# A change to a kernel

A Trainium2 kernel in raw Bass for eight cores. Each change is traced through the code before it is run; then its result is given, and at the end why.

## The reference

~~~python
import math
import jax, jax.numpy as jnp
from jax import lax
import numpy as np
D_MODEL = 2048
BATCH = 8
SEQ = 2048
DEPTH = 1
D_ATT = D_MODEL // 2
ATT_HEAD_DIM = 128
N_ATT_HEADS = D_ATT // ATT_HEAD_DIM
Q_BLOCK = 128
D_SSD = D_MODEL
SSD_HEAD_DIM = 64
N_SSD_HEADS = D_SSD // SSD_HEAD_DIM
SSD_GROUPS = 8
D_STATE = 128
CONV_K = 4
CHUNK = 128
D_XBC = D_SSD + 2 * SSD_GROUPS * D_STATE
D_MIX = D_ATT + D_SSD
PROJ_SIZES = (D_ATT, D_ATT, D_ATT, N_ATT_HEADS, D_ATT, D_SSD, D_XBC, N_SSD_HEADS)
D_PROJ = sum(PROJ_SIZES)
NORM_EPS = 1e-5
kernel_name = "fox_ssd_parallel_heads_deepnorm"
def _split_points(sizes):
    pts, acc = [], 0
    for s in sizes[:-1]:
        acc += s
        pts.append(acc)
    return pts
def layer_norm(v, g, b):
    vf = v.astype(jnp.float32)
    mu = jnp.mean(vf, axis=-1, keepdims=True)
    var = jnp.mean(jnp.square(vf - mu), axis=-1, keepdims=True)
    out = (vf - mu) * lax.rsqrt(var + NORM_EPS) * g.astype(jnp.float32) + b.astype(jnp.float32)
    return out.astype(v.dtype)
def fox_attention(q, k, v, log_f):
    b, l, h, d = q.shape
    nb = l // Q_BLOCK
    scale = 1.0 / math.sqrt(d)
    F = jnp.cumsum(log_f.astype(jnp.float32), axis=1)
    Fk = F.transpose(0, 2, 1)
    kf = k.astype(jnp.float32)
    vf = v.astype(jnp.float32)
    qb = q.astype(jnp.float32).reshape(b, nb, Q_BLOCK, h, d).transpose(1, 0, 2, 3, 4)
    Fq = Fk.reshape(b, h, nb, Q_BLOCK).transpose(2, 0, 1, 3)
    q_pos = jnp.arange(l).reshape(nb, Q_BLOCK)
    k_pos = jnp.arange(l)
    def block(args):
        qi, Fi, pos = args
        s = jnp.einsum('bqhd,bkhd->bhqk', qi, kf) * scale
        s = s + (Fi[..., :, None] - Fk[..., None, :])
        s = jnp.where(pos[:, None] >= k_pos[None, :], s, -jnp.inf)
        p = jax.nn.softmax(s, axis=-1)
        return jnp.einsum('bhqk,bkhd->bqhd', p, vf)
    out = lax.map(block, (qb, Fq, q_pos))
    return out.transpose(1, 0, 2, 3, 4).reshape(b, l, h * d)
def causal_depthwise_conv(u, w, bias):
    c = u.shape[-1]
    out = lax.conv_general_dilated(
        u, w[:, None, :].astype(u.dtype), window_strides=(1,), padding=[(CONV_K - 1, 0)],
        dimension_numbers=('NWC', 'WIO', 'NWC'), feature_group_count=c)
    return out + bias
def ssd_chunked(xs, dt, A, Bm, Cm):
    b, l, H, P = xs.shape
    G, N = Bm.shape[2], Bm.shape[3]
    r = H // G
    c = l // CHUNK
    X = xs.astype(jnp.float32).reshape(b, c, CHUNK, G, r, P)
    dtc = dt.reshape(b, c, CHUNK, G, r)
    Bc = Bm.astype(jnp.float32).reshape(b, c, CHUNK, G, N)
    Cc = Cm.astype(jnp.float32).reshape(b, c, CHUNK, G, N)
    a_cs = jnp.cumsum(dtc * A.reshape(G, r), axis=2)
    Xdt = X * dtc[..., None]
    a_t = a_cs.transpose(0, 1, 3, 4, 2)
    seg = a_t[..., :, None] - a_t[..., None, :]
    causal = jnp.tril(jnp.ones((CHUNK, CHUNK), dtype=bool))
    decay = jnp.exp(jnp.where(causal, seg, -jnp.inf))
    cb = jnp.einsum('bclgn,bcsgn->bcgls', Cc, Bc)
    m = cb[:, :, :, None] * decay
    y_diag = jnp.einsum('bcgrls,bcsgrp->bclgrp', m, Xdt)
    decay_end = jnp.exp(a_cs[:, :, -1:] - a_cs)
    states = jnp.einsum('bclgn,bclgr,bclgrp->bcgrpn', Bc, decay_end, Xdt)
    chunk_decay = jnp.exp(a_cs[:, :, -1])
    def step(carry, inp):
        st, dec = inp
        return carry * dec[..., None, None] + st, carry
    init = jnp.zeros((b, G, r, P, N), jnp.float32)
    _, prev = lax.scan(step, init, (states.transpose(1, 0, 2, 3, 4, 5), chunk_decay.transpose(1, 0, 2, 3)))
    prev = prev.transpose(1, 0, 2, 3, 4, 5)
    y_off = jnp.einsum('bclgn,bcgrpn,bclgr->bclgrp', Cc, prev, jnp.exp(a_cs))
    return (y_diag + y_off).reshape(b, l, H, P)
def gated_group_rmsnorm(y, z, w):
    b, l, d = y.shape
    u = (y.astype(jnp.float32) * jax.nn.silu(z.astype(jnp.float32))).reshape(b, l, SSD_GROUPS, d // SSD_GROUPS)
    u = u * lax.rsqrt(jnp.mean(jnp.square(u), axis=-1, keepdims=True) + NORM_EPS)
    return u.reshape(b, l, d) * w.astype(jnp.float32)
def hybrid_mixer(x, w_in, b_forget, conv_w, conv_b, dt_bias, a_log, d_skip, ssd_norm_w, w_out):
    b, l, _ = x.shape
    proj = x @ w_in
    q, k, v, f_logit, z_att, z_ssd, xbc, dt_raw = jnp.split(proj, _split_points(PROJ_SIZES), axis=-1)
    log_f = jax.nn.log_sigmoid(f_logit.astype(jnp.float32) + b_forget.astype(jnp.float32))
    att = fox_attention(q.reshape(b, l, N_ATT_HEADS, ATT_HEAD_DIM),
                        k.reshape(b, l, N_ATT_HEADS, ATT_HEAD_DIM),
                        v.reshape(b, l, N_ATT_HEADS, ATT_HEAD_DIM), log_f)
    att = att * jax.nn.silu(z_att.astype(jnp.float32))
    xbc = jax.nn.silu(causal_depthwise_conv(xbc, conv_w, conv_b))
    xs, Bm, Cm = jnp.split(xbc, [D_SSD, D_SSD + SSD_GROUPS * D_STATE], axis=-1)
    xs = xs.reshape(b, l, N_SSD_HEADS, SSD_HEAD_DIM)
    dt = jax.nn.softplus(dt_raw.astype(jnp.float32) + dt_bias.astype(jnp.float32))
    A = -jnp.exp(a_log.astype(jnp.float32))
    y = ssd_chunked(xs, dt, A, Bm.reshape(b, l, SSD_GROUPS, D_STATE), Cm.reshape(b, l, SSD_GROUPS, D_STATE))
    y = y + d_skip.astype(jnp.float32)[:, None] * xs.astype(jnp.float32)
    y = gated_group_rmsnorm(y.reshape(b, l, D_SSD), z_ssd, ssd_norm_w)
    mixed = jnp.concatenate([att, y], axis=-1).astype(x.dtype)
    return mixed @ w_out
def setup_inputs(seed: int = 0) -> dict:
    key = jax.random.key(seed)
    ks = jax.random.split(key, 12)
    beta = (8.0 * DEPTH) ** -0.25
    x = jax.random.normal(ks[0], (BATCH, SEQ, D_MODEL), jnp.float32)
    w_in = jax.random.normal(ks[1], (DEPTH, D_MODEL, D_PROJ), jnp.float32) * D_MODEL ** -0.5
    b_forget = 2.0 + 0.5 * jax.random.normal(ks[2], (DEPTH, N_ATT_HEADS), jnp.float32)
    conv_w = jax.random.normal(ks[3], (DEPTH, CONV_K, D_XBC), jnp.float32) * CONV_K ** -0.5
    conv_b = 0.02 * jax.random.normal(ks[4], (DEPTH, D_XBC), jnp.float32)
    dt0 = jnp.exp(jax.random.uniform(ks[5], (DEPTH, N_SSD_HEADS), jnp.float32,
                                     math.log(1e-3), math.log(1e-1)))
    dt_bias = dt0 + jnp.log(-jnp.expm1(-dt0))
    a_log = jnp.log(jax.random.uniform(ks[6], (DEPTH, N_SSD_HEADS), jnp.float32, 1.0, 16.0))
    d_skip = 1.0 + 0.1 * jax.random.normal(ks[7], (DEPTH, N_SSD_HEADS), jnp.float32)
    ssd_norm_w = 1.0 + 0.1 * jax.random.normal(ks[8], (DEPTH, D_SSD), jnp.float32)
    w_out = jax.random.normal(ks[9], (DEPTH, D_MIX, D_MODEL), jnp.float32) * (D_MIX ** -0.5) * beta
    ln_g = 1.0 + 0.1 * jax.random.normal(ks[10], (DEPTH, D_MODEL), jnp.float32)
    ln_b = 0.02 * jax.random.normal(ks[11], (DEPTH, D_MODEL), jnp.float32)
    return {"x": x, "w_in": w_in, "b_forget": b_forget, "conv_w": conv_w, "conv_b": conv_b,
            "dt_bias": dt_bias, "a_log": a_log, "d_skip": d_skip, "ssd_norm_w": ssd_norm_w,
            "w_out": w_out, "ln_g": ln_g, "ln_b": ln_b}
def reference(x, w_in, b_forget, conv_w, conv_b, dt_bias, a_log, d_skip, ssd_norm_w, w_out, ln_g, ln_b):
    alpha = (2.0 * DEPTH) ** 0.25
    for i in range(DEPTH):
        h = hybrid_mixer(x, w_in[i], b_forget[i], conv_w[i], conv_b[i], dt_bias[i], a_log[i],
                         d_skip[i], ssd_norm_w[i], w_out[i])
        x = layer_norm(alpha * x + h.astype(x.dtype), ln_g[i], ln_b[i])
    return x
~~~

## The kernel

This version passes the check below. Parts that the changes do not touch are left out, as marked.

~~~python
import math
import numpy as np
import ml_dtypes
import concourse.bass as bass
import concourse.mybir as mybir
from concourse.bass_utils import run_bass_kernel_spmd
F32 = mybir.dt.float32
BF16 = mybir.dt.bfloat16
I32 = mybir.dt.int32
AF = mybir.ActivationFunctionType
ALU = mybir.AluOpType
L = 2048
# ... lines 13 to 19 left out
ENGS = ("pe", "act", "dve", "pool", "sp")
# ... lines 21 to 27 left out
class Prog:
# ... lines 29 to 40 left out
    def _collect(self, eng, reads, writes):
# ... lines 42 to 53 left out
        for b in reads:
# ... lines 55 to 68 left out
    def _mark(self, tok, reads, writes):
        for b in reads:
# ... lines 71 to 75 left out
    def op(self, eng, fn, reads=(), writes=(), signal=True):
        self._sem(eng)
        ex = [b for b in reads if b.excl and b not in writes]
        if ex:
            writes = list(writes) + ex
        waits = self._collect(eng, reads, writes)
# ... lines 82 to 87 left out
        self._mark(tok, reads, writes)
# ... lines 89 to 91 left out
    def dma(self, eng, pairs, key, reads=(), writes=(), **kw):
        key = "d:" + key
        self._sem(key)
        waits = self._collect(eng, reads, writes)
        for i, (o, a) in enumerate(pairs):
            def fn(e, o=o, a=a):
                return e.dma_start(out=o, in_=a, **kw)
            self.ops[eng].append((waits if i == 0 else {}, fn, (key, 16)))
        self.cnt[key] += 16 * len(pairs)
        tok = (key, self.cnt[key])
        self.snap[tok] = dict(self.known[eng])
        self._mark(tok, reads, writes)
        self.nwaits += len(waits)
        return tok
# ... lines 106 to 117 left out
    def emit(self):
        nc = self.nc
        from contextlib import ExitStack
        with ExitStack() as st:
# ... lines 122 to 140 left out
            block.sync(run("sp"))
def inherit(news, olds):
    for n in news:
        for o in olds:
            for k, v in list(o.r.items()) + ([o.w] if o.w else []):
                if n.r.get(k, 0) < v:
                    n.r[k] = v
# ... lines 148 to 157 left out
    def alloc(self, shape, dtype, name="t"):
        esz = 2 if dtype == BF16 else 4
        nbytes = int(np.prod(shape[1:])) * esz
        off = (self.cur + 31) // 32 * 32
        self.offs[name] = off
        assert off + nbytes <= self.top, "SBUF overflow %s need %d at %d top %d" % (name, nbytes, off, self.top)
        self.cur = off + nbytes
        self.peak = max(self.peak, self.cur)
        self.n += 1
        return self.nc.alloc_sbuf_tensor_at("%s_%s%d" % (name, self.tag, self.n), list(shape), dtype, offset=off)
# ... lines 168 to 200 left out
CP_FIELDS = [("ident", 128), ("mask4", 512), ("ones", 512), ("selAneg", 1024),
             ("sel127", 128), ("prm3", 3), ("dskip", 32), ("normw", 2048), ("lng", 2048),
# ... lines 203 to 221 left out
def make_cpack(b_forget, conv_w, conv_b, dt_bias, a_log, d_skip, ssd_norm_w, ln_g, ln_b):
    offs, tot = cp_layout()
    cp = np.zeros((128, tot), np.float32)
    def put(name, arr):
        o, w = offs[name]
        cp[:, o:o + w] = arr
# ... lines 228 to 250 left out
    put("normw", np.tile(ssd_norm_w[None, :], (128, 1)))
# ... lines 252 to 257 left out
    return cp
# ... lines 259 to 270 left out
def build_program(dbg=False, phases=3):
# ... lines 272 to 281 left out
    mixs = nc.dram_tensor("mixs", [16, 128, 24, 128], BF16, kind="ExternalOutput" if dbg else "Internal").ap()
    b_mix = [[] for _ in range(16)]
    cbs_d = nc.dram_tensor("cbs_d", [2, 8, 512], BF16, kind="Internal").ap()
    b_cbsd = Buf("cbs_d")
    wob = nc.dram_tensor("wob", [128, 24, D], BF16, kind="Internal").ap()
    b_wob = [Buf("wob%d" % i) for i in range(24)]
    acs_d = nc.dram_tensor("acs_d", [8, 16, 4, 128], F32, kind="Internal").ap()
    b_acsd = Buf("acs_d")
# ... lines 290 to 293 left out
    def cp(name, a=0, b=None):
        o, w = coffs[name]
        if b is None:
            b = w
        return cpack[:, o + a:o + b]
    def MM(outap, lhsT, rhs, start, stop, reads, writes, signal=None):
        if signal is None:
            signal = stop
        return p.op("pe", lambda e: e.matmul(outap, lhsT, rhs, start=start, stop=stop), reads, writes, signal)
    def TR(outap, in_, ident, reads, writes, signal=True):
        return p.op("pe", lambda e: e.transpose(outap, in_, ident), reads, writes, signal)
    def ACT(outap, in_, func, reads, writes, bias=None, scale=1.0, accum=None):
# ... lines 306 to 312 left out
        return p.op("act", fn, reads, writes)
    def TT(eng, outap, in0, in1, op, reads, writes):
        return p.op(eng, lambda e: e.tensor_tensor(out=outap, in0=in0, in1=in1, op=op), reads, writes)
    def TS(eng, outap, in0, s1, s2, op0, op1, reads, writes):
# ... lines 317 to 320 left out
        return p.op(eng, fn, reads, writes)
    def STT(eng, outap, in0, scalar, in1, op0, op1, reads, writes):
        return p.op(eng, lambda e: e.scalar_tensor_tensor(out=outap, in0=in0, scalar=scalar, in1=in1,
                                                          op0=op0, op1=op1), reads, writes)
    def CPY(eng, outap, in_, reads, writes):
        if eng == "act":
            return p.op("act", lambda e: e.copy(out=outap, in_=in_), reads, writes)
        return p.op(eng, lambda e: e.tensor_copy(out=outap, in_=in_), reads, writes)
# ... lines 329 to 337 left out
    mask4_bf = mem.alloc([128, 512], BF16, "mask4")
# ... lines 339 to 342 left out
    b_const = Buf("const")
# ... lines 344 to 356 left out
    def SILU2(outap, psum_ap, reads, writes, in_view=None, tt_view=None):
        k = tti[0] % 2
        tti[0] += 1
        ACT(ttb[k][:, :], psum_ap, AF.Tanh, reads, [b_tt[k]], scale=0.5)
        tv = ttb[k][:, :] if tt_view is None else tt_view(ttb[k][:, :])
        pv = psum_ap if in_view is None else in_view(psum_ap)
        STT("dve", outap, tv, 1.0, pv, ALU.add, ALU.mult, [b_tt[k]] + list(reads), writes)
    p.dma("pool", [(ident_bf[:, :], cp("ident")), (mask4_bf[:, :], cp("mask4")), (ones_bf[:, :], cp("ones")),
                   ], "constbf", writes=[b_const])
    p.dma("sp", [(ident_f[:, :], cp("ident")), (ones_f[:, :], cp("ones", 0, 128)), (prm[:, 0:3], cp("prm3")),
                 (dskip[:, :], cp("dskip"))], "constf", writes=[b_const, b_prm])
    slab_i = [0]
    def load_slab(name):
# ... lines 370 to 374 left out
        p.dma("pool", [(dst, src)], "slab%d" % i, writes=[b_slab[i]])
# ... lines 376 to 379 left out
    for kc in range(16):
        p.dma("pool", [(xT_bf[:, :, kc, :], xTv[:, kc, :].rearrange("p (q w) -> p q w", q=4))], "xT%d" % kc,
# ... lines 382 to 392 left out
    b_q = [Buf("q%d" % i) for i in range(3)]; b_k = [Buf("k%d" % i) for i in range(3)]
# ... lines 394 to 400 left out
    def load_vz(hp):
        o, W = woffs["vz%d" % hp]
        src = wpack[:, o:o + 16 * W].rearrange("p (kc w) -> p kc w", w=W)
        p.dma("pool", [(vz_slab[:, :, :], src)], "vz", writes=[b_vz])
    def load_qk(h):
        o, W = woffs["qk%d" % h]
        src = wpack[:, o:o + 16 * W].rearrange("p (kc w) -> p kc w", w=W)
        p.dma("pool", [(slabs[h % 2][:, :, :], src)], "slab%d" % (h % 2), writes=[b_slab[h % 2]])
    def gen_vz(hp):
        vs = hp % 2
        for t in range(16):
# ... lines 412 to 421 left out
            STT("dve", gz[vs][:, t, :], ttb[k][:, 0:256], 1.0, banks[bk][:, 256:512], ALU.add, ALU.mult,
                [b_tt[k], bkb[bk]], [b_gz[vs]])
            yield
    def gen_qk(h):
        slab, bs = slabs[h % 2], b_slab[h % 2]
        hs = h % 3
        for j in range(2):
            for g4 in range(4):
# ... lines 430 to 435 left out
                if j == 0:
                    ACT(qT[hs][:, g4 * 512:(g4 + 1) * 512], banks[bk][:, :], AF.Copy, [bkb[bk]], [b_q[hs]],
                        scale=SCALE)
                else:
                    CPY("dve", kT[hs][:, g4 * 512:(g4 + 1) * 512], banks[bk][:, :], [bkb[bk]], [b_k[hs]])
# ... lines 441 to 459 left out
    p.dma("sp", [(s127[:, :], cp("sel127"))], "s127", writes=[b_s127])
    p.op("dve", lambda e: e.memset(vp[0][:, :, :, 128:130], 2.0), [], [b_vp[0]])
    load_vz(0)
    p.dma("pool", [(selA_bf[:, :, :].rearrange("p a b -> p (a b)"), cp("selAneg"))], "selA", writes=[b_const])
# ... lines 464 to 467 left out
    p.dma("sp", [(cbg_f[:, :], cpack[0:8, coffs["convbg"][0]:coffs["convbg"][0] + 512])], "cbg", writes=[b_cbg])
    CPY("dve", cbg_h[:, :], cbg_f[:, :], [b_cbg], [b_cbg])
    TT("dve", cbg_l[:, :], cbg_f[:, :], cbg_h[:, :], ALU.subtract, [b_cbg], [b_cbg])
    p.dma("sp", [(cbs_d[0], cbg_h[:, :]), (cbs_d[1], cbg_l[:, :])], "cbsd", reads=[b_cbg], writes=[b_cbsd])
    TS("dve", prm[:, 3:4], prm[:, 0:1], -1.0, None, ALU.mult, None, [b_const], [b_prm])
    ACT(prm[:, 5:6], prm[:, 2:3], AF.Exp, [b_prm], [b_prm])
    TS("dve", prm[:, 4:5], prm[:, 5:6], -1.0, None, ALU.mult, None, [b_prm], [b_prm])
    def split3(src, bsrc, dst, bdst):
        CPY("dve", dst[:, :], src[:, :], [bsrc], [bdst])
        TT("dve", r1[:, :], src[:, :], dst[:, :], ALU.subtract, [bsrc, bdst], [b_r1])
        CPY("dve", dst[32:64, :], r1[32:64, :], [b_r1], [bdst])
        CPY("dve", tmpb[64:96, :], r1[64:96, :], [b_r1], [b_tmpb])
        TT("dve", r1[64:96, :], r1[64:96, :], tmpb[64:96, :], ALU.subtract, [b_r1, b_tmpb], [b_r1])
# ... lines 481 to 502 left out
    p.op("dve", lambda e: e.tensor_tensor_scan(out=Gf[:, :], data0=ones_f[:, 0:1].to_broadcast([128, L]),
                                               data1=Gf[:, :], initial=0.0, op0=ALU.mult, op1=ALU.add),
         [b_G, b_const], [b_G])
# ... lines 506 to 508 left out
    for c in range(16):
        p.op("dve", lambda e, c=c: e.tensor_tensor_scan(
            out=acsT[:, c * 128:(c + 1) * 128], data0=ones_f[:, 0:1].to_broadcast([128, 128]),
            data1=dtA[:, c * 128:(c + 1) * 128], initial=0.0, op0=ALU.mult, op1=ALU.add), [b_dtA, b_const], [b_acs])
    p.dma("sp", [(acs_d[g].rearrange("c h l -> h c l"),
                  acsT[4 * g:4 * g + 4, :].rearrange("h (c l) -> h c l", c=16)) for g in range(8)],
          "acsd", reads=[b_acs], writes=[b_acsd])
    if phases >= 1:
        for _ in gen_vz(0):
            pass
        load_vz(1)
    for t in range(16):
        TR(banks[2][:, t * 8:(t + 1) * 8], Gf[0:8, t * 128:(t + 1) * 128], ident_f[0:8, 0:8],
           [b_G, b_const], [bkb[2]], signal=(t == 15))
    for (src, bsrc, bk) in ((dtT, b_dtT, 3), (acsT, b_acs, 4), (dtA, b_dtA, 5)):
        for c in range(16):
            TR(banks[bk][:, c * 32:(c + 1) * 32], src[0:32, c * 128:(c + 1) * 128], ident_f[0:32, 0:32],
               [bsrc, b_const], [bkb[bk]], signal=(c == 15))
# ... lines 527 to 531 left out
    for g in range(1, 4):
        TT("dve", G_off[:, g - 1, 0:4 * g, :], G_tok[:, 0:4 * g, :],
           g_r[:, g - 1, :].unsqueeze(1).to_broadcast([128, 4 * g, 8]), ALU.subtract,
           [b_Gtok, b_dG], [b_Gtok])
        TT("dve", dG[:, 4 * g - 4:4 * g, :], G_tok[:, 4 * g:4 * g + 4, :],
           g_r[:, g - 1, :].unsqueeze(1).to_broadcast([128, 4, 8]), ALU.subtract,
# ... lines 538 to 543 left out
    for c in range(16):
        MM(banks[6][:, c * 32:(c + 1) * 32], ones_f[:, :], dtA_tok[:, c, :], c == 0, c == 15,
           [b_atok, b_const], [bkb[6]])
    ACT(fl(cd_bc), banks[6][:, :], AF.Exp, [bkb[6]], [b_ssdc])
    ACT(fl(ea_tok), fl(a_tok), AF.Exp, [b_atok], [b_ssdc])
    TT("dve", fl(dtde), banks[6][:, :], fl(a_tok), ALU.subtract, [bkb[6], b_atok], [b_ssdc])
    ACT(fl(dtde), fl(dtde), AF.Exp, [b_ssdc], [b_ssdc])
    TT("dve", fl(dtde), fl(dtde), fl(dt_tok), ALU.mult, [b_ssdc], [b_ssdc])
    for tbl in (dt_tok, dtde, ea_tok):
        TS("dve", fl(tbl), fl(tbl), 0.5, None, ALU.mult, None, [b_ssdc], [b_ssdc])
    TS("dve", dskip[:, :], dskip[:, :], 0.5, None, ALU.mult, None, [b_const], [b_const])
    TS("dve", fl(nb_tok), fl(dt_tok), 1e-18, None, ALU.max, None, [b_ssdc], [b_ssdc])
    ACT(fl(nb_tok), fl(nb_tok), AF.Ln, [b_ssdc], [b_ssdc])
    TT("dve", fl(nb_tok), fl(nb_tok), fl(a_tok), ALU.subtract, [b_ssdc, b_atok], [b_ssdc])
    if phases >= 1:
        for _ in gen_qk(0):
            pass
# ... lines 561 to 564 left out
    if phases >= 1:
# ... lines 566 to 578 left out
        inherit(b_q[1:] + b_k[1:] + b_gz[1:] + b_vp[1:] + b_P + b_acc + b_rv + b_atg + b_att, m1_bufs)
        for _ in gen_qk(1):
            pass
# ... lines 582 to 584 left out
        in_att = [False]
        offs_of.update(att_offs)
        o = offs_of
        RA = Mem(nc, o["Fst"], o["gz0"])
        RB = Mem(nc, o["gz0"], o["vz_slab"])
        RC = Mem(nc, o["vz_slab"], m1)
        RD1 = Mem(nc, m1, o["qT2"])
        RE = Mem(nc, o["qT2"], o["gz1"])
        RD2 = Mem(nc, o["gz1"], mem.top)
        for r_ in (RA, RB, RC, RD1, RE, RD2):
            r_.offs = offs_of
            r_.tag = "r"
        for i in (2, 3):
            slabs.append(RC.alloc([128, 16, 256], BF16, "slab%d" % i))
            b_slab.append(Buf("slab%d" % i))
        uT = RB.alloc([128, 4, 515], BF16, "uT")
        dg = [RB.alloc([128, 16, 128], BF16, "dg0"), RD1.alloc([128, 16, 128], BF16, "dg1")]
        cbst = [RB.alloc([128, 512], BF16, "cbst0"), RD1.alloc([128, 512], BF16, "cbst1")]
        BT = [RB.alloc([128, 512], BF16, "BT%d" % i) for i in range(2)]
        CT = [RB.alloc([128, 512], BF16, "CT%d" % i) for i in range(2)]
# ... lines 605 to 620 stand in the diff
        uf = [RD2.alloc([128, 256], F32, "uf%d" % i) for i in range(6)]
        cb_bf = [RA.alloc([128, 128], BF16, "cb_bf%d" % i) for i in range(2)]
        dec_bf = [RA.alloc([128, 512], BF16, "dec%d" % i) for i in range(2)]
        MT_bf = [RA.alloc([128, 512], BF16, "MT%d" % i) for i in range(2)]
        Xdd = [RA.alloc([128, 256], BF16, "Xdd%d" % i) for i in range(2)]
        xd = [RA.alloc([128, 256], F32, "xd%d" % i) for i in range(2)]
        t1 = [RA.alloc([128, 256], F32, "t1%d" % i) for i in range(2)]
        t2 = [RA.alloc([128, 256], F32, "t2%d" % i) for i in range(2)]
        carry = RA.alloc([128, 256], F32, "carry")
        prev_bf = RA.alloc([128, 256], BF16, "prev_bf")
        b_nmr = Buf("nmr")
        def bufs(n, k):
            return [Buf("%s%d" % (n, i)) for i in range(k)]
# ... lines 634 to 640 stand in the diff
        b_junk = Buf("junk")
        def load_seq(k):
            g, kind = k // 3, k % 3
            if g > 7:
                return
            o, W = woffs[("bc%d", "xs%d", "z%d")[kind] % g]
            src = wpack[:, o:o + 16 * W].rearrange("p (kc w) -> p kc w", w=W)
            p.dma("pool", [(slabs[k % 4][:, :, :], src)], "slab%d" % (k % 4), writes=[b_slab[k % 4]])
        def load_dg(g):
            if g < 8:
                p.dma("pool", [(dg[g % 2][:, :, :].rearrange("p a b -> p (a b)"), convdg[g])], "dg%d" % (g % 2),
                      writes=[b_dg[g % 2]])
        def load_small(g):
            if g < 8:
                p.dma("sp", [(cbst[g % 2][0:2, :], cbs_d[:, g, :])], "cbst%d" % (g % 2), reads=[b_cbsd],
                      writes=[b_cbst[g % 2]])
                p.dma("sp", [(normw[g % 2][:, :], cp("normw", g * 256, (g + 1) * 256))], "normw%d" % (g % 2),
                      writes=[b_normw[g % 2]])
        def load_w(kb0, kb1):
            for kb in range(kb0, kb1):
                dst = w_bf[:, kb, :] if kb < 16 else w_ex[:, kb - 16, :]
                wr = [b_w[kb]] + (b_xT[kb // 4] if kb < 16 else [])
# ... lines 663 to 674 stand in the diff
            return ap2d.rearrange("p (a b) -> p a b", a=4)
        abank = [0]
        A_BANKS = [2, 3, 6, 7]
        pending = []
        def nextA():
            if in_att[0]:
                return nextP()
            abank[0] += 1
            return A_BANKS[abank[0] % len(A_BANKS)]
        def gen_A(Q):
            g, q = Q // 4, Q % 4
            s, par = g % 2, Q % 2
            if q == 0:
                p.op("dve", lambda e: e.memset(uT[:, :, 0:3], 0.0), [], b_uT)
            else:
                CPY("dve", uT[:, :, 0:3], uT[:, :, 512:515], [], b_uT)
            if q == 0 and g > 0:
                pending.append(lambda: load_seq(3 * g + 3))
            sbc, sxs, sz = 3 * g, 3 * g + 1, 3 * g + 2
            def proj(j):
# ... lines 695 to 704 left out
            def conv_fm(j):
# ... lines 706 to 710 left out
                MM(banks[bk][:, :], cbst[s][:, j * 128:(j + 1) * 128], ones_bf[:, :], False, True,
                   [b_cbst[s], b_const], [bkb[bk]])
                SILU2(dst[:, :], banks[bk][:, :], [bkb[bk]], [bd])
                yield 1.1
            def conv_tok(j):
                bk = nextA()
                MM(banks[bk][:, :].rearrange("p (a b) -> p a b", a=4), ones_bf[:, 0:128],
                   cbst[s][:, j * 128:(j + 1) * 128].unsqueeze(1).to_broadcast([128, 4, 128]), True, False,
                   [b_const, b_cbst[s]], [bkb[bk]], signal=False)
# ... lines 720 to 728 left out
            def tr_B():
                bk = nextA()
                bv = banks[bk].bitcast(BF16)
                for cc in range(4):
                    TR(bv[:, cc * 128:(cc + 1) * 128], BT[par][:, cc * 128:(cc + 1) * 128], ident_bf[:, :],
                       [b_BT[par], b_const], [bkb[bk]], signal=(cc == 3))
# ... lines 735 to 753 left out
                pending.append(lambda: load_seq(3 * g + 4))
            yield from conv_fm(2)
            yield from proj(0)
            yield from conv_fm(3)
            yield from proj(1)
            if q == 3:
                pending.append(lambda: load_seq(3 * g + 5))
            yield from tr_B()
            yield from conv_tok(0)
            yield from conv_tok(1)
            yield -1
            yield from z_unit(0)
            yield from z_unit(1)
            if g == 7:
                if q < 3:
                    pending.append(lambda: load_w(4 * q, 4 * q + 4))
                else:
                    load_w(12, 16)
        def idx(n):
            g, c = n // 16, n % 16
            return g, c, (n // 4) % 2, n % 4, n % 2
# ... lines 775 to 781 stand in the diff
                ACT(dec_bf[i2][:, hl * 128:(hl + 1) * 128], abc[i3][:, hl * 128:(hl + 1) * 128], AF.Exp,
                    [b_abc[i3], b_ssdc], [b_dec[i2]], bias=nb_tok[:, c, 4 * g + hl:4 * g + hl + 1])
        def front_mid(n):
            g, c, par, cq, i2 = idx(n)
            hs4 = slice(4 * g, 4 * g + 4)
            TT("dve", MT_bf[i2][:, :].rearrange("p (a b) -> p a b", a=4),
               dec_bf[i2][:, :].rearrange("p (a b) -> p a b", a=4),
               cb_bf[i2][:, :].unsqueeze(1).to_broadcast([128, 4, 128]), ALU.mult,
               [b_dec[i2], b_cb[i2]], [b_MT[i2]])
            TT("pool", v4(Xdd[i2][:, :]), v4(xs_tok[par][:, cq, :]), bc4(dtde[:, c, hs4]), ALU.mult,
               [b_xs[par], b_ssdc], [b_Xdd[i2]])
            TT("pool", v4(xd[i2][:, :]), v4(xs_tok[par][:, cq, :]), bc4(dskip[:, hs4]), ALU.mult,
               [b_xs[par], b_const], [b_xd[i2]])
        def back_pe(n):
            g, c, par, cq, i2 = idx(n)
            ck = slice(cq * 128, (cq + 1) * 128)
            for hl in range(4):
                MM(banks[1][:, hl * 64:(hl + 1) * 64], MT_bf[i2][:, hl * 128:(hl + 1) * 128],
                   xs_tok[par][:, cq, hl * 64:(hl + 1) * 64], hl == 0, hl == 3 and c == 0,
                   [b_MT[i2], b_xs[par]], [bkb[1]], signal=(hl == 3 and c == 0))
            if c < 15:
                MM(banks[5][:, 0:256], B_tok[par][:, cq, :], Xdd[i2][:, :], True, True,
                   [b_Btok[par], b_Xdd[i2]], [bkb[5]])
            if c > 0:
                MM(banks[1][:, 256:512], CT[par][:, ck], prev_bf[:, :], False, True,
                   [b_CT[par], b_prev], [bkb[1]])
        def back_ew(n):
            g, c, par, cq, i2 = idx(n)
            hs4 = slice(4 * g, 4 * g + 4)
            if 0 < c < 15:
                TT("dve", v4(carry[:, :]), v4(carry[:, :]), bc4(cd_bc[:, c, hs4]), ALU.mult, [b_ssdc], [b_carry])
            if c == 0:
                TS("dve", carry[:, :], banks[5][:, 0:256], 0.5, None, ALU.mult, None, [bkb[5]], [b_carry])
            elif c < 15:
                STT("dve", carry[:, :], banks[5][:, 0:256], 0.5, carry[:, :], ALU.mult, ALU.add,
                    [bkb[5]], [b_carry])
            if c < 15:
                CPY("act", prev_bf[:, :], carry[:, :], [b_carry], [b_prev])
            if c > 0:
                TT("dve", v4(t1[i2][:, :]), v4(banks[1][:, 256:512]), bc4(ea_tok[:, c, hs4]), ALU.mult,
                   [bkb[1], b_ssdc], [b_t1[i2]])
                TT("dve", t2[i2][:, :], t1[i2][:, :], banks[1][:, 0:256], ALU.add,
                   [b_t1[i2], bkb[1]], [b_t2[i2]])
                TT("pool", t2[i2][:, :], t2[i2][:, :], xd[i2][:, :], ALU.add, [b_xd[i2]], [b_t2[i2]])
            else:
                TT("dve", t2[i2][:, :], xd[i2][:, :], banks[1][:, 0:256], ALU.add,
                   [b_xd[i2], bkb[1]], [b_t2[i2]])
            TT("pool", uf[n % 6][:, :], t2[i2][:, :], gz_tok[par][:, cq, :], ALU.mult, [b_t2[i2], b_gzt[par]],
               [b_uf[n % 6]])
        def post_sq(n):
            i2, i8 = n % 2, n % 8
            ACT(junk[:, :], uf[n % 6][:, :], AF.Square, [b_uf[n % 6]], [b_junk, b_ss[i8]], scale=1.0 / 16.0,
                accum=ss[:, i8:i8 + 1])
        def post_rs(n0, k):
            i8 = n0 % 8
            x, y, w = ss[:, i8:i8 + k], rstd[:, i8:i8 + k], nrw[:, 0:k]
            bs, br = b_ss[i8:i8 + k], b_rstd[i8:i8 + k]
            TS("dve", x, x, 4.0 * EPS, None, ALU.add, None, [], bs)
            TS("dve", y.bitcast(I32), x.bitcast(I32), 1, None, ALU.logical_shift_right, None, bs, br)
            TS("dve", y.bitcast(I32), y.bitcast(I32), -1.0, 1597463007.0, ALU.mult, ALU.add, [], br)
            for _ in range(3):
                STT("dve", w, y, -0.5, y, ALU.mult, ALU.mult, br, [b_nrw])
                STT("dve", w, w, 1.0, x, ALU.mult, ALU.mult, bs, [b_nrw])
                STT("dve", y, w, 1.5, y, ALU.add, ALU.mult, [b_nrw], br)
        def post_yn(n):
            g, c, par, cq, i2 = idx(n)
            i8 = n % 8
            STT("dve", yn_bf[i2][:, :], uf[n % 6][:, :], rstd[:, i8:i8 + 1], normw[g % 2][:, :], ALU.mult, ALU.mult,
                [b_uf[n % 6], b_rstd[i8], b_normw[g % 2]], [b_yn[i2]])
        def post_tr(n):
            g, c, par, cq, i2 = idx(n)
            xbv = banks[4].bitcast(BF16)
            for j in range(2):
                TR(xbv[:, j * 128:(j + 1) * 128], yn_bf[i2][:, j * 128:(j + 1) * 128], ident_bf[:, :],
                   [b_yn[i2], b_const], [bkb[4]], signal=(j == 1))
            CPY("act" if n % 2 else "dve", ysm[i2][:, :, :].rearrange("p a b -> p (a b)"), xbv[:, 0:256],
                [bkb[4]], [b_ysm[i2]])
            bm = Buf("mix")
            mix_toks.append(p.dma("sp", [(mixs[c, :, 8 + 2 * g:10 + 2 * g, :], ysm[i2][:, :, :])],
                                  "ysm%d" % i2, reads=[b_ysm[i2]], writes=[bm]))
            b_mix[c].append(bm)
# ... lines 863 to 875 left out
        ssd_bufs = (b_cbst + b_BT + b_CT + b_Btok + b_xs + b_gzt + b_abc + b_cb + b_dec
                    + b_MT + b_Xdd + b_xd + b_t1 + b_t2 + [b_carry, b_prev])
# ... lines 878 to 881 left out
        early_b = b_uT + b_dg[0:1] + b_cbst[0:1] + b_BT + b_CT + b_Btok + b_xs + b_gzt
        mb = [at("slab0", [128, 24, 128], BF16, "mb0"), at("slab2", [128, 24, 128], BF16, "mb1")]
        xt = [at("slab1", [128, D], F32, "xt0"), at("slab3", [128, D], F32, "xt1")]
        b_mb = bufs("mb", 3); b_xt = bufs("xt", 3)
        inherit([b_mb[0]], [b_slab[0]]); inherit([b_mb[1]], [b_slab[2]])
        lng = at("uT", [128, D], F32, "lng")
        b_lng = Buf("lng"); b_lnb = Buf("lnb"); b_st = bufs("st", 2); b_mv = bufs("mv", 2); b_sc2 = bufs("sc2", 2)
        late = {}
        def alloc_late():
# ... lines 891 to 893 left out
            inherit([b_lnb, b_xt[2], b_mb[2]], ssd_bufs)
        def load_mb(t):
            if t < 16:
                p.dma("sp", [(mb[t % 3][:, :, :].rearrange("p k t -> p (k t)"), mixs[t].rearrange("p k t -> p (k t)"))],
                      "mb%d" % (t % 3), reads=b_mix[t], writes=[b_mb[t % 3]])
        def load_x(t):
            if t < 16:
                p.dma("sp", [(xt[t % 3][:, :], x_tok[t * 128:(t + 1) * 128, :])], "xt%d" % (t % 3),
                      writes=[b_xt[t % 3]])
        def wv(kb, n):
            return w_bf[:, kb, n * 512:(n + 1) * 512] if kb < 16 else w_ex[:, kb - 16, n * 512:(n + 1) * 512]
        def gen_out():
            for t in range(16):
                ms = t % 3
                r = xt[ms] if ms < len(xt) else None
                if t == 0:
                    inherit([b_xt[0]], [b_slab[1]]); inherit([b_xt[1]], [b_slab[3]])
                    inherit([b_lng], b_uT + b_dg[0:1])
                    load_x(0)
                    p.dma("sp", [(lng[:, :], cp("lng"))], "lng", writes=[b_lng])
# ... lines 914 to 917 left out
                def mm(n, kb, start, stop):
                    MM(banks[bk4[n]][:, :], mb[ms][:, kb, :], wv(kb, n), start, stop, [b_mb[ms], b_w[kb]],
                       [bkb[bk4[n]]])
                def evac(n):
                    rr = xt[ms][:, n * 512:(n + 1) * 512]
                    STT("dve", rr, rr, ALPHA, banks[bk4[n]][:, :], ALU.mult, ALU.add, [bkb[bk4[n]]], [b_xt[ms]])
                    p.op("dve", lambda e, n=n, rr=rr, sc=sc: e.bn_stats(out=st6[sc][:, n, :], in_=rr), [b_xt[ms]], [b_st[sc]])
# ... lines 925 to 935 left out
                        yield 0.9
                else:
                    for n in range(4):
                        for kb in range(24):
                            mm(n, kb, kb == 0, kb == 23)
                            if kb % 6 == 5 and kb < 23:
                                yield 1.3
                        evac(n)
                        yield 1.3
                if t == 0:
                    while "lnb" not in late:
                        yield 0.0
                    p.dma("sp", [(late["lnb"][:, :], cp("lnb"))], "lnb", writes=[b_lnb])
                load_mb(t + 2)
                load_x(t + 2)
                r = xt[ms]
                p.op("dve", lambda e, sc=sc: e.bn_aggr(out=mv[sc][:, :], in_=st6[sc][:, :, :].rearrange("p a b -> p (a b)")),
                     [b_st[sc]], [b_mv[sc]])
                TS("dve", sc2[sc][:, 0:1], mv[sc][:, 1:2], EPS, None, ALU.add, None, [b_mv[sc]], [b_sc2[sc]])
                ACT(sc2[sc][:, 0:1], sc2[sc][:, 0:1], AF.Sqrt, [b_sc2[sc]], [b_sc2[sc]])
# ... lines 956 to 964 stand in the diff
                        STT("dve", r[:, cs], r[:, cs], sc2[sc][:, 0:1], late["lnb"][:, cs], ALU.mult, ALU.add,
                            [b_sc2[sc], b_lnb], [b_pc[i]])
                    else:
                        TS("dve", nmr[:, 0:1], mv[sc][:, 0:1], sc2[sc][:, 0:1], -1.0, ALU.mult, ALU.mult,
                           [b_mv[sc], b_sc2[sc]], [b_nmr])
                        ACT(r[:, cs], r[:, cs], AF.Identity, [b_nmr, b_sc2[sc], b_xt[ms]], [b_pc[i]],
                            bias=nmr[:, 0:1], scale=sc2[sc][:, 0:1])
                        TT("pool", r[:, cs], r[:, cs], lng[:, cs], ALU.mult, [b_lng], [b_pc[i]])
                        TT("pool", r[:, cs], r[:, cs], late["lnb"][:, cs], ALU.add, [b_lnb], [b_pc[i]])
                    out_toks.append(p.dma("sp", [(out[t * 128:(t + 1) * 128, cs], r[:, cs])], "rr%d%d" % (ms, i),
                                          reads=[b_pc[i]]))
                inherit([b_xt[ms]], b_pc)
        steps = [(h, g, kb) for h in range(8) for g in range(4) for kb in range(4 * g + 4)]
        trq = []
        def S_mm(i):
            h, g, kb = steps[i]
            hs = h % 3
            sb = 2 + (i % 2)
            j = kb - 4 * g
            c0 = j * 128 if j > 0 else 0
# ... lines 985 to 987 left out
            MM(banks[sb][:, c0:512], kT[hs][:, kb * 128:(kb + 1) * 128], qT[hs][:, q0:q0 + n],
               True, not diag, [b_k[hs], b_q[hs]], [bkb[sb]], signal=not diag)
            if diag:
                MM(banks[sb][:, c0:512], selA_bf[:, h, :], Fst[:, q0:q0 + n],
                   False, False, [b_const, b_F], [bkb[sb]], signal=False)
                MM(banks[sb][:, c0:c0 + 128], ident_bf[:, :], mask4_bf[:, 0:128],
                   False, True, [b_const], [bkb[sb]], signal=True)
# ... lines 995 to 1019 left out
        def O_fin(h, g):
            s = g % 2
            vs, hl = (h // 2) % 2, h % 2
            for hf in range(2):
                dst = acc[s][:, 2 * hf:2 * hf + 2, 0:129]
                src = banks[6 + hf][:, :].rearrange("p (a b) -> p a b", a=2)[:, :, 0:129]
                if g > 0:
                    TT("dve", dst, src, dst, ALU.add, [bkb[6 + hf], b_acc[s]], [b_acc[s]])
# ... lines 1028 to 1034 left out
        def O_tr(h, g):
# ... lines 1036 to 1039 left out
            for qb in range(4):
                TR(bv[:, qb * 128:(qb + 1) * 128], atg[s][:, qb, :], ident_bf[:, :], [b_atg[s], b_const], [bkb[bk]],
                   signal=(qb == 3))
            CPY("act", attst[a3][:, :], bv[:, 0:512], [bkb[bk]], [b_att[a3]])
            bm = Buf("mix")
            mix_toks.append(p.dma("sp", [(mixs[4 * g:4 * g + 4, :, h, :].rearrange("t p w -> p t w"),
                                          attst[a3][:, :].rearrange("p (t w) -> p t w", t=4))], "att%d" % a3,
                                  reads=[b_att[a3]], writes=[bm]))
            for t in range(4 * g, 4 * g + 4):
                b_mix[t].append(bm)
        gen = None
        done = 0
        in_att[0] = True
        A_COST = 26.8
        S_mm(0)
        for i, (h, g, kb) in enumerate(steps):
            i_pair = i % 80
            if i_pair == 0:
                hp = h // 2
                gen = gen_pair(hp + 1) if hp < 3 else None
                done = 0
# ... lines 1061 to 1073 stand in the diff
                    state.update(gen=gen_A(0), spent=0.0)
            if i % 10 == 0 and i < 240:
                kb_ = i // 10
                p.dma("pool", [(wob[:, kb_, :], w_v[:, kb_, :])], "wob%d" % kb_, writes=[b_wob[kb_]])
            if i >= 240 and i % 80 in (8, 24, 56):
                load_seq({8: 1, 24: 2, 56: 3}[i % 80])
            E_act(i)
            if i_pair == 79 and gen is not None:
                for _ in gen:
                    pass
            if i + 1 < len(steps):
                S_mm(i + 1)
            if hp == 3 and i_pair >= 12:
                run_A(A_COST * (i_pair - 11) / 66)
            if gen is not None:
                while done < (i_pair + 1) * 128 // 80:
                    done += 1
                    next(gen, None)
            PV_mm(i)
            if kb == 4 * g - 1:
                O_off(h, g)
            if kb == 4 * g + 3:
                O_fin(h, g)
                trq.append((i + 3, h, g))
            if trq and trq[0][0] <= i:
                _, h2, g2 = trq.pop(0)
                O_tr(h2, g2)
        for _, h2, g2 in trq:
            O_tr(h2, g2)
# ... lines 1103 to 1115 stand in the diff
                if Q + 1 < 32:
                    state.update(gen=gen_A(Q + 1), spent=0.0, mark=False)
                elif phases >= 3:
                    state.update(gen=gen_out(), spent=0.0, mark=True)
            if n == 128:
                alloc_late()
                A_BANKS.extend([0, 5])
            if n % 16 == 6 and n < 112:
                load_dg(n // 16 + 1)
                load_small(n // 16 + 1)
                if n // 16 == 6:
                    load_w(16, 24)
            if n == 118 and phases >= 3:
                load_mb(0)
            jobs = pending[:]
            del pending[:]
            base = state["spent"] if n > 124 else A_COST * cq / 4
            if n < 128:
                back_pe(n)
                if n + 1 < 128:
# ... lines 1136 to 1155 stand in the diff
        for job in pending:
            job()
        A_BANKS.extend([1, 4])
        run_A(1e9)
    p.wait_all("sp", out_toks + mix_toks)
    p.emit()
    return nc, p, mem
_CACHE = {}
def kernel(x, w_in, b_forget, conv_w, conv_b, dt_bias, a_log, d_skip, ssd_norm_w, w_out, ln_g, ln_b):
    x = np.asarray(x, np.float32)
    wpack = make_wpack(np.asarray(w_in, np.float32)[0])
    cpack = make_cpack(np.asarray(b_forget, np.float32)[0], np.asarray(conv_w, np.float32)[0],
                       np.asarray(conv_b, np.float32)[0], np.asarray(dt_bias, np.float32)[0],
                       np.asarray(a_log, np.float32)[0], np.asarray(d_skip, np.float32)[0],
                       np.asarray(ssd_norm_w, np.float32)[0], np.asarray(ln_g, np.float32)[0],
                       np.asarray(ln_b, np.float32)[0])
    wo = np.ascontiguousarray(np.asarray(w_out, np.float32)[0])
    cdg = make_convdg(np.asarray(conv_w, np.float32)[0])
    nc, _, _ = build_program()
    in_maps = []
    for b in range(NCORES):
        in_maps.append({"x_tok": np.ascontiguousarray(x[b]), "xT": np.ascontiguousarray(x[b].T),
# ... lines 1178 to 1180 left out
~~~

## The check

Each version is built for the chip and then run in the instruction-level simulator with its race detector on. The run must end, and the outputs must be finite and agree with the reference within bounds. A version can fail by a data race, a semaphore race, a deadlock, NaN or inf, wrong values, a read of memory that it has not written, or a refusal by the build. The simulator fills memory that was never written with NaN and refuses most reads of bytes that still belong to an earlier tile.

## Change 1, to the kernel above

~~~diff
--- before.py
+++ after.py
@@ -605,16 +605,16 @@
         B_tok = [RB.alloc([128, 4, 128], BF16, "B_tok%d" % i) for i in range(2)]
         xs_tok = [RB.alloc([128, 4, 256], BF16, "xs_tok%d" % i) for i in range(2)]
         gz_tok = [RB.alloc([128, 4, 256], BF16, "gz_tok%d" % i) for i in range(2)]
-        abc = [RE.alloc([128, 512], F32, "abc%d" % i) for i in range(3)]
-        normw = [RE.alloc([128, 256], F32, "normw0"), RD1.alloc([128, 256], F32, "normw1")]
-        junk = RE.alloc([128, 256], BF16, "junk")
-        ss = RE.alloc([128, 8], F32, "ss")
-        rstd = RE.alloc([128, 8], F32, "rstd")
-        nrw = RE.alloc([128, 8], F32, "nrw")
-        st6 = [RE.alloc([128, 4, 6], F32, "st6%d" % i) for i in range(2)]
-        mv = [RE.alloc([128, 2], F32, "mv%d" % i) for i in range(2)]
-        sc2 = [RE.alloc([128, 2], F32, "sc2%d" % i) for i in range(2)]
-        nmr = RE.alloc([128, 2], F32, "nmr")
+        abc = [RE.alloc([128, 512], F32, "abc%d" % i) for i in range(4)]
+        normw = [RA.alloc([128, 256], F32, "normw0"), RD1.alloc([128, 256], F32, "normw1")]
+        junk = RA.alloc([128, 256], BF16, "junk")
+        ss = RA.alloc([128, 8], F32, "ss")
+        rstd = RA.alloc([128, 8], F32, "rstd")
+        nrw = RA.alloc([128, 8], F32, "nrw")
+        st6 = [RA.alloc([128, 4, 6], F32, "st6%d" % i) for i in range(2)]
+        mv = [RA.alloc([128, 2], F32, "mv%d" % i) for i in range(2)]
+        sc2 = [RA.alloc([128, 2], F32, "sc2%d" % i) for i in range(2)]
+        nmr = RA.alloc([128, 2], F32, "nmr")
         yn_bf = [RD1.alloc([128, 256], BF16, "yn%d" % i) for i in range(2)]
         ysm = [RD1.alloc([128, 2, 128], BF16, "ysm%d" % i) for i in range(2)]
         w_ex = RD2.alloc([128, 8, D], BF16, "w_ex")
@@ -634,7 +634,7 @@
         b_uT = bufs("uT", 4); b_dg = bufs("dg", 2); b_cbst = bufs("cbst", 2)
         b_BT = bufs("BT", 2); b_CT = bufs("CT", 2); b_Btok = bufs("Btok", 2)
         b_xs = bufs("xs", 2); b_gzt = bufs("gzt", 2)
-        b_abc = bufs("abc", 3); b_normw = bufs("normw", 2); b_cb = bufs("cb", 2); b_dec = bufs("dec", 2)
+        b_abc = bufs("abc", 4); b_normw = bufs("normw", 2); b_cb = bufs("cb", 2); b_dec = bufs("dec", 2)
         b_MT = bufs("MT", 2); b_Xdd = bufs("Xdd", 2); b_xd = bufs("xd", 2); b_t1 = bufs("t1", 2)
         b_t2 = bufs("t2", 2); b_uf = bufs("uf", 6); b_carry = Buf("carry"); b_prev = Buf("prev")
         b_yn = bufs("yn", 2); b_ysm = bufs("ysm", 2); b_ss = bufs("ss", 8); b_rstd = bufs("rstd", 8); b_nrw = Buf("nrw")
@@ -663,12 +663,12 @@
                 p.dma("sp", [(dst, wob[:, kb, :])], "w%d" % kb, reads=[b_wob[kb]], writes=wr)
         def load_abc(i):
             if i < 128:
-                p.dma("sp", [(abc[i % 3][:, :], acs_d[i // 16, i % 16].rearrange("h l -> (h l)")
-                              .unsqueeze(0).to_broadcast([128, 512]))], "abc%d" % (i % 3),
-                      reads=[b_acsd], writes=[b_abc[i % 3]])
+                p.dma("sp", [(abc[i % 4][:, :], acs_d[i // 16, i % 16].rearrange("h l -> (h l)")
+                              .unsqueeze(0).to_broadcast([128, 512]))], "abc%d" % (i % 4),
+                      reads=[b_acsd], writes=[b_abc[i % 4]])
         def mask_abc(i):
             if i < 128:
-                TT("pool", abc[i % 3][:, :], abc[i % 3][:, :], mask4_bf[:, :], ALU.add, [b_const], [b_abc[i % 3]])
+                TT("pool", abc[i % 4][:, :], abc[i % 4][:, :], mask4_bf[:, :], ALU.add, [b_const], [b_abc[i % 4]])
         def bc4(ap2d):
             return ap2d.unsqueeze(2).to_broadcast([128, 4, 64])
         def v4(ap2d):
@@ -775,7 +775,7 @@
         def front(n):
             g, c, par, cq, i2 = idx(n)
             ck = slice(cq * 128, (cq + 1) * 128)
-            i3 = n % 3
+            i3 = n % 4
             MM(banks[0][:, 0:128], BT[par][:, ck], CT[par][:, ck], True, True, [b_BT[par], b_CT[par]], [bkb[0]])
             ACT(cb_bf[i2][:, :], banks[0][:, 0:128], AF.Copy, [bkb[0]], [b_cb[i2]], scale=0.25)
             for hl in range(4):
@@ -956,9 +956,10 @@
                 p.op("dve", lambda e, sc=sc: e.reciprocal(out=sc2[sc][:, 0:1], in_=sc2[sc][:, 0:1]), [b_sc2[sc]],
                      [b_sc2[sc]])
                 b_pc = [Buf("pc%d" % i) for i in range(4)]
-                for i in range(4):
+                inherit(b_pc, [b_xt[ms]])
+                for i in ((3, 0, 1, 2) if t == 15 else (0, 1, 2, 3)):
                     cs = slice(i * 512, (i + 1) * 512)
-                    b_pc[i].w = b_xt[ms].w
+                    pass
                     if i < 3 or t < 15:
                         STT("dve", r[:, cs], r[:, cs], mv[sc][:, 0:1], lng[:, cs], ALU.subtract, ALU.mult,
                             [b_mv[sc], b_lng, b_xt[ms]], [b_pc[i]])
@@ -1061,13 +1062,12 @@
                 if hp == 3:
                     inherit(early_b, [b_gz[0], b_vp[0]])
                     inherit(b_slab[2:4], [b_vz])
-                    inherit(b_abc + b_normw[0:1] + [b_junk, b_nrw, b_nmr] + b_ss + b_rstd + b_st + b_mv + b_sc2,
-                            [b_q[2], b_k[2]])
+                    inherit(b_abc, [b_q[2], b_k[2]])
                     load_seq(0)
                     load_dg(0)
                     p.op("dve", lambda e: e.memset(cbst[0][:, :], 0.0), [], [b_cbst[0]])
-                    load_small(0)
-                    for k_ in range(3):
+                    p.dma("sp", [(cbst[0][0:2, :], cbs_d[:, 0, :])], "cbst0", reads=[b_cbsd], writes=[b_cbst[0]])
+                    for k_ in range(4):
                         load_abc(k_)
                     mask_abc(0)
                     mask_abc(1)
@@ -1103,13 +1103,15 @@
         att_bufs = ([b_F, b_Gtok, b_const] + b_q + b_k + b_gz + b_vp + b_P + b_acc + b_rv + b_atg + b_att)
         in_att[0] = False
         inherit(b_dg[1:] + b_cbst[1:] + b_normw[1:] + b_yn + b_ysm + b_w[16:24] + b_uf + b_cb + b_dec + b_MT + b_Xdd
-                + b_xd + b_t1 + b_t2 + [b_carry, b_prev], att_bufs)
+                + b_xd + b_t1 + b_t2 + [b_carry, b_prev] + b_normw[0:1] + [b_junk, b_nrw, b_nmr] + b_ss + b_rstd + b_st + b_mv
+                + b_sc2, att_bufs)
+        p.dma("sp", [(normw[0][:, :], cp("normw", 0, 256))], "normw0", writes=[b_normw[0]])
         p.op("dve", lambda e: e.memset(cbst[1][:, :], 0.0), [], [b_cbst[1]])
         front(0)
         front_mid(0)
         A_COST = 26.8
         LAG = 5
-        for n in range(128 + LAG):
+        for n in range(128 + LAG + 1):
             Q, cq = n // 4, n % 4
             if cq == 0 and n <= 124:
                 run_A(1e9)
@@ -1136,20 +1138,20 @@
                     if (n + 1) % 4 == 0:
                         run_A(0, need_mark=True)
                     front(n + 1)
-                load_abc(n + 3)
+                load_abc(n + 4)
                 mask_abc(n + 2)
                 back_ew(n)
-            if n >= LAG:
+            if LAG <= n < 128 + LAG:
                 post_yn(n - LAG)
             run_A(base + A_COST / 8)
-            if n < 128:
-                post_sq(n)
+            if 0 < n <= 128:
+                post_sq(n - 1)
             if n + 1 < 128:
                 front_mid(n + 1)
             for job in jobs:
                 job()
-            if n >= LAG:
-                post_tr(n - LAG)
+            if n > LAG:
+                post_tr(n - LAG - 1)
             run_A(base + A_COST / 4)
             if cq == 0 and n > 0:
                 post_rs(n - 4, 4)
~~~

### Trace

1. The hunks, in order.
   - `abc` grows from 3 to 4 tiles of 2048 B in `RE`. `normw0`, `junk`, `ss`, `rstd`, `nrw`, `st6`, `mv`, `sc2`, `nmr` move from `RE` to the front of `RA`.
   - `b_abc` gets 4 Bufs.
   - `load_abc` and `mask_abc` index modulo 4, with a new key `abc3`.
   - `front` reads `abc[n % 4]`.
   - `gen_out` seeds `b_pc` with `inherit`, and tile 15 takes its pieces in the order 3, 0, 1, 2.
   - At `hp == 3`, only `b_abc` inherits from `b_q[2]`/`b_k[2]`; `load_small(0)` becomes a `cbst[0]` DMA; 4 `abc` loads are issued.
   - After attention, the moved Bufs inherit `att_bufs` and `normw[0]` is loaded. The loop grows from 133 to 134 trips.
   - `load_abc` runs 4 ahead, `post_sq` one trip later, `post_tr` one trip later.

2. Space in `RE`. The old contents, with 32 B alignment: abc 6144, normw0 to 7168, junk to 7680, three 32 B tiles to 7776, st6 to 7968, mv at 7968 and 8000, sc2 at 8032 and 8064, nmr 8096 to 8104. The new contents are 4 × 2048 = 8192 B. The region runs from `qT2` to `gz1`. `qT`, and `kT` if it sits there, hold 2048 BF16 columns, 4096 B each, so the pair is 8192 B. The declarations are left out, but the `b_q[2], b_k[2]` inheritance agrees with the pair, and 8192 fits it exactly.

3. Space in `RA`. Old contents: cb 512, dec 2048, MT 2048, Xdd 1024, xd, t1 and t2 2048 each, carry 1024, prev 512, total 13312 B. The moved tiles add 1024 + 512 + 96 + 192 + 128 + 8, which is 1984 with the last padded to 32 B, so about 15300 B. The end of `RA` is the offset of `gz0`, whose preceding allocations are left out. `Fst` alone is 4096 B if BF16, and other attention tiles precede `gz0`. The total cannot be formed; an overflow is not shown.

4. Are the four `abc` slots ordered? Before the loop, loads 0 to 3 and masks 0 and 1 are issued; `front(0)` reads slot 0. At n=0: `front(1)` reads slot 1, `load_abc(4)` writes slot 0, `mask_abc(2)` touches slot 2. At n=50: `front(51)` reads slot 3, `load_abc(54)` writes slot 2, whose reader `front(50)` was issued at n=49, and `mask_abc(52)` touches slot 0, loaded at n=48. At n=124 and later, `if i < 128` stops the loads. Every access names `b_abc[i % 4]`, so the load carries the ACT reads, and the mask carries the DMA. Each slot has its own DMA key, so successive increments on one key are separated by the slot's mask and reads. This closes at `writes=[b_abc[i % 4]]`.

5. Can `abc3` be loaded during attention over a live tile? Heads 6 and 7 use slots `h % 3` = 0 and 1, while slot 2 was last used by head 5. `inherit(b_abc, [b_q[2], b_k[2]])` carries those last reads to all four tiles.

6. Are the moved tiles touched during attention, while `RA` still holds `Fst`? `gen_A(0)` in its printed parts uses `uT`, `cbst`, slabs and the token tiles. The only early user was the `normw` half of `load_small(0)`, now replaced by the `cbst0` DMA alone. `normw[0]` is loaded after the new `inherit(..., att_bufs)`, in that order, and every other moved Buf is in the same list. `post_yn(0)` reads `normw[0]` at n=5 with `b_normw[0]` as a read, so it waits for the DMA. The wait list names only earlier operations, so SP cannot close a cycle there.

7. Does the later `post_sq` still precede `post_rs`? At n=4, `post_sq(3)` is issued, then `post_rs(0, 4)`; `post_yn(0)` comes at n=5. At n=8, slots 4 to 7 are complete after `post_sq(7)`, and `post_yn(4)` comes at n=9. At n=128, `post_sq(127)` precedes `post_rs(124, 4)`; `post_yn(124)` comes at n=129 and `post_yn(127)` at n=132. The call at n=132 works again on slots 0 to 3, which hold finite values and whose `rstd` was read by `post_yn(123)` at n=128. It existed before, since 133 trips include n=132.

8. The `uf` ring of 6: at n=10 `back_ew` writes slot 4, last read by `post_sq(4)` at n=5 and `post_yn(4)` at n=9. The later square is still well inside the ring, and the Bufs add the waits. The `ss` slot of `post_sq(n-1)` was consumed by `post_rs` at the latest 5 trips before. Both close.

9. The `yn_bf` pair: at n=6 `post_yn(1)` writes parity 1, then `post_tr(0)` reads parity 0. At n=7 `post_yn(2)` overwrites parity 0 after that read. At n=133 the `post_yn` guard `n < 128 + LAG` is false, and `post_tr(127)` runs. All 128 chunks reach `mixs`. Chunk 127's DMA is appended to `b_mix[15]` at n=133; `load_mb(15)` must be issued after that. It comes from `gen_out` at t=13, and up to n=133 `run_A` budgets limit that generator: after n=124 base is its spent cost, plus A_COST/4 = 6.7 a trip, while a tile costs tens of units. Tile 13 cannot be reached then.

   The earliest is `load_mb(0)` at n=118. It needs chunk 0's pieces only; group 7, chunk 0 is n=112, and its `post_tr(112)` is now issued at n=118. Order within that trip: `if n == 118 ... load_mb(0)` stands before `post_tr(n - LAG - 1)`. Then `b_mix[0]` lacks the last `bm` when `load_mb(0)` collects.

10. Check against the old order: `post_tr(112)` ran at n = 112 + 5 = 117, one trip before `load_mb(0)`. Now n=118 gives `post_tr(118 - 6)` = `post_tr(112)` late in that trip. `load_mb` passes `reads=b_mix[t]`, the list at that moment, which holds earlier groups and attention but not group 7. Blocks `8 + 2*7` = 22 and 23 of `mixs[0]` are therefore read by an SP DMA issued before the SP DMA that writes them. The read needs no wait on the write, and each write uses a fresh `Buf("mix")`, so the write has no wait on the read either. Program order also puts the load first.

11. Which result follows? Those DRAM bytes, 256 columns by 128 tokens of `mixs[0]`, are never written before, since `mixs` is Internal and each chunk's group slice is written once. `mb[0]` thus receives either unwritten bytes (NaN in the simulator) or, in a race, late data. The Trainium skill's DMA page says two DMAs are ordered only by a completion semaphore, so queue order gives nothing. The load is enqueued ahead, with the TR, copy and store behind it; its other waits, on `b_slab[0]` and earlier `b_mix` writes, do not depend on `post_tr(112)`. The read of unwritten bytes and the unordered pair are the same fault.

12. The rest. `inherit(b_pc, [b_xt[ms]])` puts the tile's writer and readers into `b_pc[i].r`, and the first operation also reads `b_xt[ms]`, so the seeding holds. The order 3, 0, 1, 2 touches disjoint columns. `alloc_late` lines are left out; nothing can be rested on them.

13. Weighing. The certain fault is `load_mb(0)` at n=118 ahead of `post_tr(112)`. The order pair has no semaphore between load and store of `mixs[0]` blocks 22 and 23. A race detector sees a DRAM read and write that no semaphore orders; a strict memory check would first see unwritten bytes. Since the SP queue starts the load before the store, the unwritten read is close behind as an alternative. The forecast is a failure, most likely reported as the data race.

Verdict before the run: it fails with a data race (chance of passing: 4 in 100).

### Result

The version produced NaN or inf.

~~~text
NonfiniteError: mixs has 32768 nan elements, 8.333333333333332%
~~~

## Trying a fix

Step 10 found this fault: `load_mb(0)` at n=118 precedes `post_tr(112)`. The message's 32768 NaN elements are 128 × 2 × 128, blocks 22 and 23 of `mixs[0]`, and 2 of 24 blocks is its 8.33 percent. The load must follow that store's issue, so n=119.

~~~diff
--- before.py
+++ after.py
@@ -1128,5 +1128,5 @@
                 if n // 16 == 6:
                     load_w(16, 24)
-            if n == 118 and phases >= 3:
+            if n == 119 and phases >= 3:
                 load_mb(0)
             jobs = pending[:]
~~~

At n=119 `b_mix[0]` already holds the Buf of the store issued by `post_tr(112)` late in trip 118, so the load waits for it and closes no cycle. `gen_out` starts only at n=124, after `post_tr(117)`, so tiles 1 and 2 have their pieces by then. The remaining risk is the left-out placement of the late tiles in `alloc_late`, which could overlap the statistics moved into `RA`; the first fault would have hidden that. Chance of passing: 85 in 100.

The patched version passed the check.

The run confirms that issuing `load_mb(0)` at n = 119 cures the fault, with all four `abc` slots and both delayed stages kept; the patched version was not run on a chip. It gives up one trip of early issue for that load. Calling `post_tr(n - LAG - 1)` before the load within trip 118 would be another place to mend. The forecast's worry about where `alloc_late` puts its tiles was a guess at left-out lines, and the pass shows no harm from it.

## Why change 1 failed

The rule comes from the code: `reads=b_mix[t]` is the list as it stands when `load_mb` is called, so the load waits only for stores whose `bm` has already been appended. A store appended later gets a fresh `Buf("mix")` and does not wait for the load either. Before the change, one trip protected these lines: the last store into `mixs[0]` was issued at n = 117 and the load at n = 118.

A chip would be harmed too: the DMA page of the Trainium skill orders dependent DMAs only by a completion semaphore, and here the load is issued first, so it can take whatever DRAM held (not run).

The trace in hindsight. Steps 10 and 11 found the cause. The wrong step is 13, which ranked the unordered pair above the read of unwritten bytes. Step 11 had already noted that the load is enqueued ahead and that its waits do not depend on `post_tr(112)`, while the transpose, copy and store still follow. When the load is issued, nothing has written those bytes, and the simulator's NaN filling made NaN the reported symptom. Step 11 had left "late data" open as an alternative. Its "queue order gives nothing" is too wide: within one ring of one DMA engine the later store's write comes after the earlier load's read. Late data was not what the check reported.

Step 10 named the old margin of one trip correctly, and the patched version restores it. The trace named no separate second fault, and the pass of the patched version shows none.

To carry over. When a change delays a producer by a trip in a software-pipelined loop, recount each consumer tied to a fixed trip number against the last producer call. If a DRAM read in a float dtype is issued first and its bytes have no other writer, expect the simulator's NaN before a race report.
